# A change to a kernel

A Trainium2 kernel in Tile. Each change is traced through the code before it is run; then its result is given, and at the end why.

## The inputs

From the reference program:

~~~python
D_MODEL = 1024
BATCH = 1
SEQ = 1024
DEPTH = 1
CHUNK = 64
HEAD_DIM = 64
M_HEADS = 4
R_HEADS = 6
W_HEADS = 6
M_WIDTH = M_HEADS * HEAD_DIM
R_WIDTH = R_HEADS * HEAD_DIM
W_WIDTH = W_HEADS * HEAD_DIM
MIX_WIDTH = M_WIDTH + R_WIDTH + W_WIDTH
CONV_WIDTH = 4
W_LORA = 64
A_LORA = 64
G_LORA = 128
D_FF = -(-8 * D_MODEL // (3 * 256)) * 256
M_COLS = 4 * M_WIDTH + 2 * M_HEADS
R_COLS = 4 * R_WIDTH
W_COLS = 3 * W_WIDTH + W_LORA + A_LORA + G_LORA
P_COLS = M_COLS + R_COLS + W_COLS
RMS_EPS = 1e-6
HEAD_LN_EPS = 1e-5
RWKV_LN_EPS = 64e-5
ROPE_BASE = 10000.0
M_INIT = -1e30
kernel_name = "hybrid_mlstm_retention_rwkv7_trunk"
_first_inputs = setup_inputs
_narrow_inputs = setup_inputs
~~~

The reference program's inputs, by name, type and shape:

~~~text
x: float32 [1, 1024, 1024]
w_in: float32 [1, 1024, 3976]
ln1_g: float32 [1, 1024]
ln2_g: float32 [1, 1024]
lnf_g: float32 [1024]
m_conv: float32 [1, 4, 512]
m_b_i: float32 [1, 4]
m_b_f: float32 [1, 4]
m_ln_g: float32 [1, 256]
rw_mu: float32 [1, 1408]
rw_w0: float32 [1, 384]
rw_w_up: float32 [1, 64, 384]
rw_a0: float32 [1, 384]
rw_a_up: float32 [1, 64, 384]
rw_g_up: float32 [1, 128, 384]
rw_k_k: float32 [1, 384]
rw_k_a: float32 [1, 384]
rw_r_k: float32 [1, 384]
rw_ln_g: float32 [1, 384]
rw_ln_b: float32 [1, 384]
w_out: float32 [1, 1024, 1024]
w_gate: float32 [1, 1024, 2816]
w_up: float32 [1, 1024, 2816]
w_down: float32 [1, 2816, 1024]
~~~

## The kernel

This version passes the check below. Parts that the changes do not touch are left out, as marked.

~~~python
import math
from contextlib import ExitStack
import numpy as np
import concourse.bass as bass
import concourse.tile as tile
from concourse import mybir
from concourse._compat import with_exitstack
F32 = mybir.dt.float32
F32R = mybir.dt.float32r
AF = mybir.ActivationFunctionType
ALU = mybir.AluOpType
AX = mybir.AxisListType
PSUM = bass.MemoryType.PSUM
DRAM = bass.MemoryType.DRAM
P = 128
T = 1024
D = 1024
HF = 512
KT = 8
DH = 64
NC64 = 16
D_FF = 2816
FT = D_FF // P
EDEC = math.exp(-0.5)
M_INIT = -1e30
RMS_EPS = 1e-6
VEC = {}
_n = 0
for _name, _w in (
    ("ln1_g", 8), ("ln2_g", 8), ("lnf_g", 8), ("mu", 11), ("w0", 3), ("a0", 3), ("k_k", 3), ("k_a", 3),
    ("r_k", 3), ("ln_g", 3), ("ln_b", 3), ("m_ln_g", 2), ("conv", 16), ("b_i", 1), ("b_f", 1),
):
    VEC[_name] = (_n, _n + _w)
    _n += _w
NVEC = _n
CST = {}
_n = 0
for _name, _w in (
    ("ident", 128), ("bones", 128), ("ind", 2), ("mask_k", 64), ("mask_r", 64), ("reset", 256), ("causal", 128), ("tri", 128),
    ("qdec", 6), ("kdec", 6), ("cdec", 3), ("eps", 16),
):
    CST[_name] = (_n, _n + _w)
    _n += _w
NCST = _n
@with_exitstack
def trunk_kernel(ctx: ExitStack, tc: tile.TileContext, a: dict, out: bass.AP):
    nc = tc.nc
    V, S, G, PE, SY = nc.vector, nc.scalar, nc.gpsimd, nc.tensor, nc.sync
    const = ctx.enter_context(tc.tile_pool(name="const", bufs=1))
    act = ctx.enter_context(tc.tile_pool(name="act", bufs=4))
    dram = ctx.enter_context(tc.tile_pool(name="dram", bufs=1, space=DRAM))
    wp = ctx.enter_context(tc.tile_pool(name="wp", bufs=2))
    ev = ctx.enter_context(tc.tile_pool(name="ev", bufs=4))
    ps_a = ctx.enter_context(tc.tile_pool(name="ps_a", bufs=2, space=PSUM))
    ps_m = ctx.enter_context(tc.tile_pool(name="ps_m", bufs=2, space=PSUM))
    ps_c = ctx.enter_context(tc.tile_pool(name="ps_c", bufs=2, space=PSUM))
    ps_t = ctx.enter_context(tc.tile_pool(name="ps_t", bufs=2, space=PSUM))
    def acc_tile():
        return ps_a.tile([P, HF], F32, name="acc", tag="acc")
    def misc_tile():
        return ps_m.tile([P, HF], F32, name="misc", tag="misc")
    def chain_tile():
        return ps_c.tile([P, HF], F32, name="chain", tag="chain")
    def att_tile():
        return ps_t.tile([P, HF], F32, name="att", tag="att")
    vec = const.tile([P, NVEC], F32, name="vec")
    SY.dma_start(out=vec, in_=a["vec"])
    def vc(name, i=0):
        lo = VEC[name][0] + i
        return vec[:, lo:lo + 1]
    def cc(name):
        lo, hi = CST[name]
        return cst[:, lo:hi]
    def split_hi(hi, src, scale=1.0):
        S.activation(hi, src, AF.Copy, scale=scale)
    def split_lo(lo, src, hi, eng=None):
        (eng or V).tensor_tensor(lo, src, hi.bitcast(F32), ALU.subtract)
    def w_raw(src):
        raw = wp.tile([P, KT, P], F32, name="wraw", tag="wraw")
        SY.dma_start(out=raw, in_=src)
        return raw
    def w_split(raw, eng=None):
        hi = wp.tile([P, 1056], F32R, name="whi", tag="whi")[:, 0:1024].rearrange("p (k c) -> p k c", k=KT)
        lo = wp.tile([P, 1056], F32R, name="wlo", tag="wlo")[:, 0:1024].rearrange("p (k c) -> p k c", k=KT)
        for ks in (slice(0, 4), slice(4, 8)):
            split_hi(hi[:, ks], raw[:, ks])
            split_lo(lo[:, ks], raw[:, ks], hi[:, ks], eng)
        return hi, lo
    def load_w(src, eng=None):
        return w_split(w_raw(src), eng)
    def three(ps, hi, lo, xh, xl):
        for k in range(KT):
            PE.matmul(ps, lhsT=hi[:, k, :], rhs=xh[:, k, :], start=(k == 0), stop=False)
            PE.matmul(ps, lhsT=hi[:, k, :], rhs=xl[:, k, :], start=False, stop=False)
            PE.matmul(ps, lhsT=lo[:, k, :], rhs=xh[:, k, :], start=False, stop=(k == KT - 1))
    def rms_stats(pool, acc, ntt, tag, dst):
        ps = misc_tile()
        for t in range(ntt):
            PE.matmul(ps[:, t:t + 1], lhsT=acc[:, t * P:(t + 1) * P], rhs=ones1, start=True, stop=True)
        ms = pool.tile([P, KT], F32, name="ms", tag=f"ms{tag}")
        V.tensor_scalar(ms[:, :ntt], ps[:, :ntt], 1.0 / D, RMS_EPS, ALU.mult, ALU.add)
        G.tensor_tensor(dst[:, :ntt], ms[:, :ntt], neghalf[:, :ntt], ALU.pow)
    def rms_expand(ps, rstd, t0, n):
        for t in range(n):
            PE.matmul(ps[:, t * P:(t + 1) * P], lhsT=rstd[:, t0 + t:t0 + t + 1].broadcast_to([P, P]),
                      rhs=ident, start=True, stop=True)
    two = (0, 1)
    y_dram = [dram.tile([HF, D], F32, name=f"y_dram{h}", tag=f"y_dram{h}") for h in two]
    gate_dram = [dram.tile([KT, P, HF], F32, name=f"gate_dram{h}", tag=f"gate_dram{h}") for h in two]
    add_dram = [dram.tile([3, P, HF], F32, name=f"add_dram{h}", tag=f"add_dram{h}") for h in two]
    mqk_dram = [dram.tile([4, P, HF], F32, name=f"mqk_dram{h}", tag=f"mqk_dram{h}") for h in two]
    rqk_dram = [dram.tile([6, P, HF], F32, name=f"rqk_dram{h}", tag=f"rqk_dram{h}") for h in two]
    v_dram = [dram.tile([HF, 640], F32, name=f"v_dram{h}", tag=f"v_dram{h}") for h in two]
    GT = const.tile([P, 2, KT, 4], F32, name="GT")
    rstd = const.tile([P, KT], F32, name="rstd_x")
    rdec = const.tile([P, KT, 6], F32, name="rdec")
    RS = const.tile([P, T], F32, name="RS")
    def rows_of(q):
        return slice(q * 64, (q + 1) * 64)
    ph1 = ctx.enter_context(ExitStack())
    sb = ph1.enter_context(tc.tile_pool(name="sb", bufs=1, reuse_waits="tile"))
    at = ph1.enter_context(tc.tile_pool(name="at", bufs=1, reuse_waits="tile"))
    NT = 11
    def tmp(shape=None, name="t"):
        t = sb.tile([P, 520], F32, name=name, tag="t", bufs=NT)
        if shape is None:
            return t[:, 0:HF]
        n = int(np.prod(shape[1:]))
        v = t[:shape[0], 0:n]
        if len(shape) == 3:
            v = v.rearrange("p (a b) -> p a b", b=shape[2])
        return v
    def etmp(n=HF, name="e"):
        return ev.tile([P, 520], F32, name=name, tag="ev")[:, 0:n]
    xh = [act.tile([P, KT, HF], F32R, name="act", tag="act") for _ in two]
    xl = [act.tile([P, KT, HF], F32R, name="act", tag="act") for _ in two]
    raw0 = w_raw(a["w_cm"][0])
    sqa = [tmp(name="sqa") for _ in two]
    cst = const.tile([P, NCST], F32, name="cst")
    for h in range(2):
        sl = slice(h * HF, (h + 1) * HF)
        for k in range(KT):
            xt = etmp(name="xt")
            SY.dma_start(out=xt, in_=a["xT"][:, k, sl])
            S.activation(xh[h][:, k, :], xt, AF.Copy, scale=vc("ln1_g", k))
            V.scalar_tensor_tensor(xl[h][:, k, :], in0=xt, scalar=vc("ln1_g", k),
                                   in1=xh[h][:, k, :].bitcast(F32), op0=ALU.mult, op1=ALU.subtract)
            if k == 0:
                S.activation(sqa[h], xt, AF.Square)
            else:
                sq = tmp(name="sq")
                S.activation(sq, xt, AF.Square)
                G.tensor_tensor(sqa[h], sqa[h], sq, ALU.add)
        if h == 0:
            first_w = w_split(raw0)
            SY.dma_start(out=cst, in_=a["cst"])
    ident = cc("ident")
    neghalf = const.tile([P, 16], F32, name="neghalf")
    G.memset(neghalf, -0.5)
    ones1 = const.tile([P, 1], F32, name="ones1")
    G.memset(ones1, 1.0)
    omu = const.tile([P, 11], F32, name="omu")
    V.tensor_scalar(omu, vec[:, VEC["mu"][0]:VEC["mu"][1]], -1.0, 1.0, ALU.mult, ALU.add)
    hka = const.tile([P, 3], F32, name="hka")
    V.tensor_scalar(hka, vec[:, VEC["k_a"][0]:VEC["k_a"][1]], 0.5, None, ALU.mult)
    oka = const.tile([P, 3], F32, name="oka")
    V.tensor_scalar(oka, vec[:, VEC["k_a"][0]:VEC["k_a"][1]], -0.5, 1.0, ALU.mult, ALU.add)
    hw0 = const.tile([P, 3], F32, name="hw0")
    V.tensor_scalar(hw0, vec[:, VEC["w0"][0]:VEC["w0"][1]], 0.5, None, ALU.mult)
    ha0 = const.tile([P, 3], F32, name="ha0")
    V.tensor_scalar(ha0, vec[:, VEC["a0"][0]:VEC["a0"][1]], 0.5, None, ALU.mult)
    up = sb.tile([P, 384], F32, name="up", tag="up")
    SY.dma_start(out=up, in_=a["wa_up"])
    for h in range(2):
        rms_stats(sb, sqa[h], 4, "a", rstd[:, 4 * h:4 * h + 4])
        ps = misc_tile()
        rms_expand(ps, rstd, 4 * h, 4)
        S.copy(out=RS[:, h * HF:(h + 1) * HF], in_=ps)
    G.tensor_tensor(rdec, rstd.unsqueeze(2).broadcast_to([P, KT, 6]), cc("kdec").unsqueeze(1).broadcast_to([P, KT, 6]),
                    ALU.mult)
    def proj(idx):
        hi, lo = first_w if idx == 0 else load_w(a["w_cm"][idx], G)
        for h in range(2):
            ps = acc_tile()
            three(ps, hi, lo, xh[h], xl[h])
            yield h, ps
    def evict(ps, h, dst):
        V.tensor_tensor(dst, ps, RS[:, h * HF:(h + 1) * HF], ALU.mult)
    def shift_mix(idx, alloc_p, alloc_m):
        carry = sb.tile([P, 1], F32, name="carry", tag="carry", bufs=2)
        for h, ps in proj(idx):
            p = alloc_p()
            if h == 0:
                G.memset(p[:, 0:1], 0.0)
            else:
                G.tensor_copy(p[:, 0:1], carry)
            evict(ps, h, p[:, 1:HF + 1])
            if h == 0:
                G.tensor_copy(carry, p[:, HF:HF + 1])
            m = alloc_m()
            S.activation(m, p[:, 1:HF + 1], AF.Copy, scale=omu[:, idx:idx + 1])
            V.scalar_tensor_tensor(m, in0=p[:, 0:HF], scalar=vc("mu", idx), in1=m, op0=ALU.mult, op1=ALU.add)
            yield h, m
    wa = []
    for h, m in shift_mix(0, lambda: tmp((P, HF + 1), "rp"), lambda: sb.tile([P, HF], F32, name="wa", tag="wa", bufs=2)):
# ... lines 206 to 208 left out
    def rwkv_half(i, h, r, k, v):
        ch = slice(i * P, (i + 1) * P)
        pa = misc_tile()
        PE.matmul(pa, lhsT=up[64:128, ch], rhs=wa[h][64:128, :], start=True, stop=True)
        th = tmp(name="th")
        S.activation(th, pa, AF.Tanh, scale=0.5, bias=ha0[:, i:i + 1])
        kk = tmp(name="kk")
        S.activation(kk, k, AF.Copy, scale=vc("k_k", i))
        t1 = tmp(name="t1")
        S.activation(t1, kk, AF.Square)
        pn = misc_tile()
        for t in range(4):
            PE.matmul(pn[:, 2 * t:2 * t + 2], lhsT=t1[:, t * P:(t + 1) * P], rhs=cc("ind"), start=True, stop=True)
        rn = sb.tile([P, 8], F32, name="rn", tag="rn", bufs=2)
        V.tensor_scalar(rn, pn[:, 0:8], 1e-24, None, ALU.max)
        G.tensor_tensor(rn, rn, neghalf[:, 0:8], ALU.pow)
        S.activation(t1, th, AF.Identity, scale=hka[:, i:i + 1], bias=oka[:, i:i + 1])
        V.tensor_tensor(k, k, t1, ALU.mult)
        V.scalar_tensor_tensor(t1, in0=r, scalar=vc("r_k", i), in1=k, op0=ALU.mult, op1=ALU.mult)
        pw = misc_tile()
        PE.matmul(pw, lhsT=up[0:64, ch], rhs=wa[h][0:64, :], start=True, stop=True)
        cs = tmp(name="cs")
        S.activation(cs, pw, AF.Tanh, scale=0.5, bias=hw0[:, i:i + 1])
        V.tensor_scalar(cs, cs, 0.5, 0.5, ALU.mult, ALU.add)
        for z in (slice(0, 256), slice(256, 512)):
            V.tensor_tensor_scan(cs[:, z], data0=cc("reset"), data1=cs[:, z], initial=0.0, op0=ALU.mult, op1=ALU.add)
        er = tmp((P, 8, 65), "er")
        G.memset(er[:, :, 0:1], 1.0)
        S.activation(er[:, :, 1:65], c3(cs), AF.Exp, scale=-EDEC)
        ek = cs
        S.activation(ek, cs, AF.Exp, scale=EDEC)
        pe = misc_tile()
        for t in range(4):
            for q in range(2):
                PE.matmul(pe[rows_of(q), t * P:(t + 1) * P],
                          lhsT=rn[:, 2 * t + q:2 * t + q + 1].broadcast_to([P, 64]), rhs=ident,
                          start=True, stop=True)
        V.tensor_tensor(kk, kk, pe, ALU.mult)
        V.tensor_scalar(th, th, -0.5, -0.5, ALU.mult, ALU.add)
        V.tensor_tensor(th, th, kk, ALU.mult)
        E = sb.tile([P, 8, 2, 256], F32, name="E", tag="E", bufs=2)
        kb = sb.tile([P, 8, 2, 64], F32, name="kb", tag="kb")
# ... lines 251 to 256 left out
        for q in range(2):
            rows, orow = rows_of(q), rows_of(1 - q)
            for c0 in range(0, 8, 4):
                pgm = misc_tile()
                g4 = pgm.rearrange("p (c x) -> p c x", c=4)
                for c in range(4):
                    PE.matmul(g4[:, c, :], lhsT=kb[rows, c0 + c, :, :].rearrange("p a t -> p (a t)"),
                              rhs=E[rows, c0 + c, q, 128:256], start=True, stop=True)
                cs4 = slice(c0, c0 + 4)
                msk = cc("mask_k").unsqueeze(1).broadcast_to([P, 4, 64])
                V.tensor_tensor(E[orow, cs4, q, 192:256], g4[rows, :, 0:64], msk[rows], ALU.mult)
                V.tensor_tensor(E[orow, cs4, q, 128:192], g4[orow, :, 0:64], msk[orow], ALU.mult)
                V.tensor_tensor(E[:, cs4, q, 64:128], g4[:, :, 64:128],
                                cc("mask_r").unsqueeze(1).broadcast_to([P, 4, 64]), ALU.mult)
        dl = sb.tile([P, 8], F32, name="dl", tag="dl", bufs=3)
        G.tensor_copy(dl, er[:, :, 64])
        inv = rwkv_inverse_issue(i, h, E)
        V.tensor_tensor(kb, kb, er[:, :, 64:65].unsqueeze(3).broadcast_to([P, 8, 2, 64]), ALU.mult)
        for c0 in range(0, 8, 4):
            pt = misc_tile()
            for c in range(4):
                PE.transpose(out=pt[:, c * P:(c + 1) * P], in_=kb[:, c0 + c, :, :].rearrange("p a t -> p (a t)"),
                             identity=ident)
            S.copy(out=E[:, c0:c0 + 4, :, 0:64], in_=pt.rearrange("p (c q d) -> p c q d", c=4, q=2))
        X = sb.tile([P, 8, 2, 64], F32, name="X", tag="X", bufs=2)
        pt = misc_tile()
        for t in range(4):
            PE.transpose(out=pt[:, t * P:(t + 1) * P], in_=v[:, t * P:(t + 1) * P], identity=ident)
        p4 = pt.rearrange("p (t q d) -> p t q d", t=4, q=2)
        S.copy(out=X[64:128, 1::2, 0, :], in_=p4[64:128, :, 0, :])
        S.copy(out=X[0:64, 0::2, 1, :], in_=p4[0:64, :, 1, :])
        V.tensor_copy(X[64:128, 0::2, 0, :], p4[0:64, :, 0, :])
        V.tensor_copy(X[0:64, 1::2, 1, :], p4[64:128, :, 1, :])
        pb = misc_tile()
        PE.matmul(pb, lhsT=cc("bones"), rhs=t1, start=True, stop=True)
        V.tensor_tensor(t1, pb, v, ALU.mult)
        S.activation(t1, t1, AF.Identity, bias=vc("ln_b", i))
        SY.dma_start(out=add_dram[h][i], in_=t1)
        rwkv_inverse(i, h, E, inv)
        return dict(E=E, X=X, dl=dl)
    blk = lambda q, b: slice((1 - q) * 64 + b * 32, (1 - q) * 64 + b * 32 + 32)
    col = lambda b: slice(192 + b * 32, 224 + b * 32)
    def rwkv_inverse_issue(i, h, E):
        ab_d = dram.tile([2, 2, 8, 32, 32], F32, name="ab_d", tag=f"ab_d{i}{h}")
        for q in range(2):
            for b in range(2):
                SY.dma_start(out=ab_d[b, q].rearrange("c s t -> s c t"), in_=E[blk(q, b), :, q, col(b)])
        MN = sb.tile([64, 32, 32], F32, name="MN", tag="MN")
        R = tmp((64, 16, 32), "R")
        for g in range(2):
            SY.dma_start(out=MN[32 * g:32 * g + 32], in_=ab_d.rearrange("b q c s t -> (b q c) s t"))
        return MN, R
    def rwkv_inverse(i, h, E, inv):
        MN, R = inv
        rt = sb.tile([64, 128], F32, name="rtmp", tag="rtmp")
        for g in range(2):
            G.tensor_copy(R[32 * g:32 * g + 32], MN[32 * g:32 * g + 32, g::2, :])
        for u in range(1, 31):
            n, w = (u + 1) // 2, 31 - u
            tv = rt[:, 0:n * w].rearrange("p (s t) -> p s t", t=w)
            V.tensor_tensor(tv, R[:, 0:n, u:u + 1].broadcast_to([64, n, w]),
                            MN[:, u:u + 1, u + 1:32].broadcast_to([64, n, w]), ALU.mult)
            V.tensor_tensor(R[:, 0:n, u + 1:32], R[:, 0:n, u + 1:32], tv, ALU.add)
        r_d = dram.tile([2, 2, 8, 32, 32], F32, name="r_d", tag=f"r_d{i}{h}")
        rf = R.rearrange("p s t -> p (s t)")
        for g in range(2):
            G.memset(rf[32 * g:32 * g + 32, g::34], 1.0)
            SY.dma_start(out=r_d.rearrange("b q c (j g) t -> g (b q c) j t", g=2)[g], in_=R[32 * g:32 * g + 32])
        T11, Q = (tmp(name="tq")[:, z:z + 256].rearrange("p (c t) -> p c t", c=8) for z in (0, 256))
        pq, pr = misc_tile(), misc_tile()
        q3, r3 = (z.rearrange("p (c t) -> p c t", c=16) for z in (pq, pr))
        for q in range(2):
            for b in range(2):
                SY.dma_start(out=E[blk(q, b), :, q, col(b)], in_=r_d[b, q].rearrange("c s t -> s c t"))
            V.transpose(out=T11[blk(q, 0)], in_=E[blk(q, 0), :, q, col(0)])
        for c in range(8):
            for q in range(2):
                PE.matmul(q3[blk(q, 1), c, :], lhsT=E[blk(q, 0), c, q, col(1)], rhs=T11[blk(q, 0), c, :],
                          start=True, stop=True)
        for q in range(2):
            S.copy(out=Q[blk(q, 1)], in_=q3[blk(q, 1), 0:8])
        for c in range(8):
            for q in range(2):
                PE.matmul(r3[blk(q, 0), c, :], lhsT=Q[blk(q, 1), c, :], rhs=E[blk(q, 1), c, q, col(1)],
                          start=True, stop=True)
        for q in range(2):
            S.copy(out=E[blk(q, 0), :, q, col(1)], in_=r3[blk(q, 0), 0:8])
    def rwkv_chain(i, hv):
        st = None
        for h in range(2):
            E, X, dl = (hv[h][n] for n in ("E", "X", "dl"))
            yw = tmp((P, 8, 64), "yw")
            for c in range(8):
                first, last = h == 0 and c == 0, h == 1 and c == 7
                if first:
                    st = sb.tile([P, 64], F32, name="st", tag="st", bufs=2)
                    G.memset(st, 0.0)
                    for q in range(2):
                        G.memset(X[rows_of(q), 0, q, :], 0.0)
                chn = chain_tile()
                pm = sb.tile([P, 64], F32, name="pm", tag="pm", bufs=2)
                for q in range(2):
                    PE.matmul(chn[rows_of(1 - q), 0:64], lhsT=E[:, c, q, 128:192], rhs=X[:, c, q, :],
                              start=True, stop=True)
                V.tensor_copy(pm, chn[:, 0:64])
                for q in range(2):
                    PE.matmul(chn[rows_of(q), 64:128], lhsT=E[rows_of(1 - q), c, q, 192:256], rhs=pm[rows_of(1 - q), :],
                              start=True, stop=True)
                S.copy(out=X[0:64, c, 0, :], in_=chn[0:64, 64:128])
                V.tensor_copy(X[64:128, c, 1, :], chn[64:128, 64:128])
                for q in range(2):
                    if not last:
                        PE.matmul(chn[rows_of(q), 128:192], lhsT=E[:, c, q, 0:64], rhs=X[:, c, q, :], start=True, stop=True)
                if not last:
                    nX, n = (X, c + 1) if c < 7 else (hv[1]["X"], 0)
                    nst = sb.tile([P, 64], F32, name="st", tag="st", bufs=2)
                    for q in range(2):
                        d = rows_of(q)
                        V.scalar_tensor_tensor(nX[d, n, q, :], in0=st[d, :], scalar=dl[d, c:c + 1],
                                               in1=chn[d, 128:192], op0=ALU.mult, op1=ALU.add)
                        G.tensor_copy(nst[d, :], nX[d, n, q, :])
                for q in range(2):
                    d, o = rows_of(q), rows_of(1 - q)
                    PE.matmul(chn[o, 192:256], lhsT=E[:, c, q, 64:128], rhs=X[:, c, q, :], start=True, stop=False)
                    PE.matmul(chn[o, 192:256], lhsT=E[d, c, q, 192:256], rhs=st[d, :], start=False, stop=True)
                S.copy(out=yw[:, c, :], in_=chn[:, 192:256])
                if not last:
                    st = nst
            for q in range(2):
                cl = 640 + (2 * i + q) * 64
                SY.dma_start(out=y_dram[h][:, cl:cl + 64].rearrange("(c t) d -> t c d", t=64), in_=yw[rows_of(1 - q)])
    def rwkv_pair(i):
        rkv = [[m for _, m in shift_mix(j + i, lambda: tmp((P, HF + 1), "rp"), tmp)] for j in (2, 5, 8)]
        rwkv_chain(i, [rwkv_half(i, h, *(z[h] for z in rkv)) for h in range(2)])
    def rwkv_gate():
        gup = at.tile([P, 384], F32, name="gup", tag="ak")
        SY.dma_start(out=gup, in_=a["g_up"])
        for h, s in shift_mix(1, lambda: etmp(HF + 1, "gp"), lambda: etmp(name="sgl")):
            S.activation(s, s, AF.Tanh, scale=0.5)
            V.tensor_scalar(s, s, 0.5, 0.5, ALU.mult, ALU.add)
            for i in range(3):
                pg = att_tile()
                PE.matmul(pg, lhsT=gup[:, i * P:(i + 1) * P], rhs=s, start=True, stop=True)
                g = etmp(name="g")
                S.copy(out=g, in_=pg)
                SY.dma_start(out=gate_dram[h][5 + i], in_=g)
    def mlstm_proj(j):
        prev = None
        for h, ps in proj(11 + j):
# ... lines 406 to 411 left out
            cv = etmp(name="cv")
            S.activation(cv, p[:, 3:HF + 3], AF.Copy, scale=vc("conv", 4 * j + 3))
            for w in range(3):
                V.scalar_tensor_tensor(cv, in0=p[:, w:w + HF], scalar=vc("conv", 4 * j + w), in1=cv,
                                       op0=ALU.mult, op1=ALU.add)
            th = etmp(name="mth")
# ... lines 418 to 422 left out
    def v_proj(g):
        n, c0 = ((264, 0), (256, 264), (128, 520))[g]
        his, los = [], []
        for k0 in (0, 4):
            raw = wp.tile([P, 4, n], F32, name="vraw", tag="wraw")
            SY.dma_start(out=raw, in_=a["w_tm"][:, k0:k0 + 4, c0:c0 + n])
            hi = wp.tile([P, 1056], F32R, name="vhi", tag="whi")[:, 0:4 * n].rearrange("p (k c) -> p k c", k=4)
            lo = wp.tile([P, 1056], F32R, name="vlo", tag="wlo")[:, 0:4 * n].rearrange("p (k c) -> p k c", k=4)
# ... lines 431 to 434 left out
        for t in range(KT):
# ... lines 436 to 447 left out
            else:
                nh, h0 = n // 64, 4 * (g - 1)
                V.tensor_tensor(vt.rearrange("p (h d) -> p h d", d=64), o.rearrange("p (h d) -> p h d", d=64),
                                rdec[:, t, h0:h0 + nh].unsqueeze(2).broadcast_to([P, nh, 64]), ALU.mult)
                SY.dma_start(out=v_dram[h][ts, 256 * g:256 * g + n], in_=vt)
    def ret_proj(j):
        for h, ps in proj(15 + j):
            x = etmp(name="rx")
            evict(ps, h, x)
            SY.dma_start(out=rqk_dram[h][j], in_=x)
    def gate_proj(j):
        for h, ps in proj(21 + j):
            x = etmp(name="gx")
            evict(ps, h, x)
            th = etmp(name="gth")
            S.activation(th, x, AF.Tanh, scale=0.5)
            V.tensor_scalar(th, th, 0.5, 0.5, ALU.mult, ALU.add)
            if j < 2:
                V.tensor_scalar(th, th, vc("m_ln_g", j), None, ALU.mult)
            else:
                V.tensor_tensor(th, th, x, ALU.mult)
            SY.dma_start(out=gate_dram[h][j], in_=th)
    mg = {}
    def aq_tile(name):
        return at.tile([P, 768], F32, name=name, tag="aq", bufs=2)
    def aw_tile(name):
        return at.tile([P, 768], F32, name=name, tag="aw", bufs=2)
    def av_tile(name):
        return at.tile([P, 384], F32, name=name, tag="av", bufs=2)
    def mlstm_gates():
        lanes = aq_tile("gl")[0:32].rearrange("p (n t) -> p n t", n=6)
        ones, gi, gf, t0, t1, gg = (lanes[:, n] for n in range(6))
        G.memset(ones, 1.0)
        pt = att_tile()
        for w in range(2):
            PE.transpose(out=pt[0:32, w * P:(w + 1) * P], in_=GT[:, w].rearrange("p c h -> p (c h)"), identity=ident)
        V.tensor_scalar(gi, pt[0:32, 0:P], vc("b_i")[0:32], None, ALU.add)
        V.tensor_scalar(gf, pt[0:32, P:2 * P], vc("b_f")[0:32], None, ALU.add)
        V.scalar_tensor_tensor(t0, in0=gf, scalar=-1.0, in1=gf, op0=ALU.mult, op1=ALU.min)
        S.activation(t0, t0, AF.Exp)
        S.activation(t0, t0, AF.Ln, bias=1.0)
        V.scalar_tensor_tensor(t0, in0=gf, scalar=0.0, in1=t0, op0=ALU.min, op1=ALU.subtract)
        V.tensor_tensor_scan(gf, data0=ones, data1=t0, initial=0.0, op0=ALU.mult, op1=ALU.add)
        V.tensor_tensor(gg, gi, gf, ALU.subtract)
        V.tensor_tensor_scan(t1, data0=ones, data1=gg, initial=M_INIT, op0=ALU.mult, op1=ALU.max)
        bl_d = dram.tile([2, 32], F32, name="bl_d", tag="bl_d")
        SY.dma_start(out=bl_d[0].unsqueeze(1), in_=t1[:, P - 1:P])
        SY.dma_start(out=bl_d[1].unsqueeze(1), in_=gf[:, P - 1:P])
        m2 = at.tile([4, 2, 8], F32, name="m2", tag="m2")
        for w in range(2):
            SY.dma_start(out=m2[:, w], in_=bl_d[w].rearrange("(c h) -> h c", h=4))
        mp = at.tile([4, 9], F32, name="mp4", tag="mp4")
        G.memset(mp[:, 0:1], M_INIT)
        V.tensor_tensor_scan(mp[:, 1:9], data0=m2[:, 0], data1=m2[:, 1], initial=M_INIT, op0=ALU.max, op1=ALU.add)
        mp_d = dram.tile([32], F32, name="mp_d", tag="mp_d")
        SY.dma_start(out=mp_d.rearrange("(c h) -> h c", h=4), in_=mp[:, 0:8])
        mpl = at.tile([32, 1], F32, name="mpl", tag="mpl")
        SY.dma_start(out=mpl, in_=mp_d.unsqueeze(1))
        V.tensor_scalar(t1, t1, mpl, None, ALU.max)
        ng = at.tile([32, 1], F32, name="ngl", tag="ngl")
        V.tensor_scalar(ng, t1[:, P - 1:P], -1.0, None, ALU.mult)
        g_d = dram.tile([32, P], F32, name="g_d", tag="g_d")
        SY.dma_start(out=g_d, in_=t1)
        V.tensor_tensor(gf, gf, t1, ALU.add)
        S.activation(gf, gf, AF.Exp, scale=-1.0)
        S.activation(gi, t1, AF.Exp, scale=-1.0, bias=mpl)
        S.activation(t0, gg, AF.Exp, bias=ng)
        V.tensor_scalar(t0, t0, 0.125, None, ALU.mult)
        dec = at.tile([32, 1], F32, name="dec", tag="dec")
        S.activation(dec, mpl, AF.Exp, bias=ng)
        d_d = dram.tile([32], F32, name="d_d", tag="d_d")
        SY.dma_start(out=d_d.unsqueeze(1), in_=dec)
        decr = at.tile([P, 8, 2], F32, name="decr", tag="decr")
        dv = d_d.rearrange("(c p q) -> q c p", q=2, p=2)
        for q in range(2):
            SY.dma_start(out=decr[rows_of(q)], in_=dv[q].unsqueeze(0).broadcast_to([64, 8, 2]))
        tok = at.tile([P, 4, 8, 4], F32, name="gtok", tag="gtok")
        pt = att_tile()
        for w, z in enumerate((gg, gf, gi, t0)):
            PE.transpose(out=pt[:, w * 32:(w + 1) * 32], in_=z, identity=ident[0:32, 0:32])
        S.copy(out=tok, in_=pt[:, 0:P].rearrange("p (w c h) -> p w c h", w=4, c=8))
        mg.update(g_d=g_d, decr=decr, gs=tok[:, 0], emr=tok[:, 1], iw=tok[:, 2], sw=tok[:, 3])
    CS, RR = {}, {}
    def chunk_of(c):
        return c // 4, slice((c % 4) * P, (c % 4) * P + P)
    def mlstm_chunk(c):
        h2, sl = chunk_of(c)
        mq = aq_tile("mq")[:, 0:512].rearrange("p (k t) -> p k t", k=4)
        SY.dma_start(out=mq, in_=mqk_dram[h2][:, :, sl].rearrange("k p t -> p k t"))
        MV = av_tile("MV")[:, 0:260].rearrange("p (h d) -> p h d", h=4)
        G.memset(MV[:, :, 64:65], 1.0)
        SY.dma_start(out=MV[:, :, 0:64], in_=v_dram[h2][sl, 0:256].rearrange("p (h d) -> p h d", d=64))
        w = aw_tile("grep")[:, 0:512].rearrange("p (h t) -> p h t", h=4)
        SY.dma_start(out=w, in_=mg["g_d"][4 * c:4 * c + 4, :].unsqueeze(0).broadcast_to([P, 4, P]))
        G.tensor_tensor(w, w, cc("causal").unsqueeze(1).broadcast_to([P, 4, P]), ALU.add)
        for h in range(4):
            S.activation(w[:, h, :], w[:, h, :], AF.Exp, scale=-1.0, bias=mg["gs"][:, c, h:h + 1])
        hh = at.tile([P, 4, 65], F32, name="hh", tag="hh")
        y = at.tile([P, 4, 64], F32, name="my", tag="ay", bufs=1)
        for q in range(2):
            rows = rows_of(q)
            pss = att_tile()
            for p in range(2):
                PE.matmul(pss[:, p * P:(p + 1) * P], lhsT=mq[rows, 2 + p, :], rhs=mq[rows, p, :], start=True, stop=True)
            wq = w[:, q::2, :]
            V.scalar_tensor_tensor(wq, in0=pss[:, 0:256].rearrange("p (a b) -> p a b", a=2), scalar=0.125, in1=wq,
                                   op0=ALU.mult, op1=ALU.mult)
            po = att_tile()
            p4 = po[:, 0:260].rearrange("p (w a e) -> p w a e", w=2, a=2)
            for p in range(2):
                PE.matmul(p4[:, 0, p, :], lhsT=w[:, 2 * p + q, :], rhs=MV[:, 2 * p + q, :], start=True, stop=True)
                if c:
                    PE.matmul(p4[:, 1, p, :], lhsT=mq[rows, p, :], rhs=CS["t"][rows, p, :], start=True, stop=True)
            dst = hh[:, q::2, :]
            if c:
                V.tensor_tensor(dst, p4[:, 1], mg["iw"][:, c, q::2].unsqueeze(2).broadcast_to([P, 2, 65]), ALU.mult)
                V.tensor_tensor(dst, dst, p4[:, 0], ALU.add)
            else:
                V.tensor_copy(dst, p4[:, 0])
        dn = at.tile([P, 4], F32, name="dn", tag="dn", bufs=2)
        V.scalar_tensor_tensor(dn, in0=hh[:, :, 64], scalar=-1.0, in1=hh[:, :, 64], op0=ALU.mult, op1=ALU.max)
        V.tensor_tensor(dn, dn, mg["emr"][:, c, :], ALU.max)
        V.reciprocal(dn, dn)
        V.tensor_tensor(y, hh[:, :, 0:64], dn.unsqueeze(2).broadcast_to([P, 4, 64]), ALU.mult)
        SY.dma_start(out=y_dram[h2][sl, 0:256], in_=y.rearrange("p h d -> p (h d)"))
        if c == KT - 1:
            return
        pk = att_tile()
        for p in range(2):
            PE.transpose(out=pk[:, p * P:(p + 1) * P], in_=mq[:, 2 + p, :], identity=ident)
        ks = at.tile([P, 384], F32, name="mks", tag="ak")[:, 0:256].rearrange("p (h d) -> p h d", d=64)
        V.tensor_tensor(ks, pk[:, 0:256].rearrange("p (h d) -> p h d", d=64),
                        mg["sw"][:, c, :].unsqueeze(2).broadcast_to([P, 4, 64]), ALU.mult)
        pc = att_tile()
        p3 = pc[:, 0:130].rearrange("p (a e) -> p a e", a=2)
        for p in range(2):
            for q in range(2):
                PE.matmul(p3[rows_of(q), p, :], lhsT=ks[:, 2 * p + q, :], rhs=MV[:, 2 * p + q, :], start=True, stop=True)
        nw = at.tile([P, 2, 65], F32, name="CS", tag="CS", bufs=2)
        if c == 0:
# ... lines 588 to 593 left out
    def ret_chunk(c):
        h2, sl = chunk_of(c)
        rq = aq_tile("rq")[:, 0:768].rearrange("p (k t) -> p k t", k=6)
        rs = aw_tile("rs")[:, 0:768].rearrange("p (k t) -> p k t", k=6)
        rot = at.tile([P, 2, P], F32, name="rot", tag="rot")
        SY.dma_start(out=rot, in_=a["rot"][:, :, c * P:(c + 1) * P])
        src = rqk_dram[h2][:, :, sl].rearrange("k p t -> p k t")
        SY.dma_start(out=rq, in_=src)
        for b in range(4):
            SY.dma_start(out=rs[b * 32:(b + 1) * 32], in_=src[(b ^ 1) * 32:(b ^ 1) * 32 + 32])
        RV = av_tile("RV")
        SY.dma_start(out=RV, in_=v_dram[h2][sl, 256:640])
        G.tensor_tensor(rs, rs, rot[:, 1:2, :].broadcast_to([P, 6, P]), ALU.mult)
        V.tensor_tensor(rq, rq, rot[:, 0:1, :].broadcast_to([P, 6, P]), ALU.mult)
        V.tensor_tensor(rq, rq, rs, ALU.add)
        sw = aw_tile("rsw")[:, 0:768].rearrange("p (q a t) -> p q a t", q=2, a=3)
        y = at.tile([P, 6, 64], F32, name="ry", tag="ay", bufs=1)
        for q in range(2):
            rows = rows_of(q)
            pss = att_tile()
            for p in range(3):
                PE.matmul(pss[:, p * P:(p + 1) * P], lhsT=rq[rows, 3 + p, :], rhs=rq[rows, p, :], start=True, stop=True)
            V.tensor_tensor(sw[:, q], pss[:, 0:384].rearrange("p (a j) -> p a j", a=3),
                            cc("tri").unsqueeze(1).broadcast_to([P, 3, P]), ALU.mult)
            po = att_tile()
            p3 = po[:, 0:192].rearrange("p (a e) -> p a e", a=3)
            for p in range(3):
                hd = 2 * p + q
                PE.matmul(p3[:, p, :], lhsT=sw[:, q, p, :], rhs=RV[:, hd * 64:hd * 64 + 64], start=True, stop=(c == 0))
                if c:
                    PE.matmul(p3[:, p, :], lhsT=rq[rows, p, :], rhs=RR["t"][rows, p, :], start=False, stop=True)
            V.tensor_tensor(y[:, q::2, :], p3, cc("qdec")[:, q::2].unsqueeze(2).broadcast_to([P, 3, 64]), ALU.mult)
        SY.dma_start(out=y_dram[h2][sl, 256:640], in_=y.rearrange("p h d -> p (h d)"))
        if c == KT - 1:
            return
        pk = att_tile()
        for p in range(3):
            PE.transpose(out=pk[:, p * P:(p + 1) * P], in_=rq[:, 3 + p, :], identity=ident)
        ks = at.tile([P, 384], F32, name="rks", tag="ak")
        S.copy(out=ks, in_=pk[:, 0:384])
        pr = att_tile()
        p3 = pr[:, 0:192].rearrange("p (a e) -> p a e", a=3)
        for p in range(3):
            for q in range(2):
                hd = slice((2 * p + q) * 64, (2 * p + q) * 64 + 64)
                PE.matmul(p3[rows_of(q), p, :], lhsT=ks[:, hd], rhs=RV[:, hd], start=True, stop=True)
        nw = at.tile([P, 3, 64], F32, name="RR", tag="RR", bufs=2)
        if c:
            V.tensor_tensor(nw, p3, RR["t"], ALU.add)
            G.tensor_tensor(nw, nw, cc("cdec").unsqueeze(2).broadcast_to([P, 3, 64]), ALU.mult)
        else:
            V.tensor_tensor(nw, p3, cc("cdec").unsqueeze(2).broadcast_to([P, 3, 64]), ALU.mult)
        RR["t"] = nw
    def head_norms(t, yh, yl):
        h2, sl = chunk_of(t)
        add = av_tile("add").rearrange("p (k t) -> p k t", k=3)
        SY.dma_start(out=add, in_=add_dram[h2][:, :, sl].rearrange("k p t -> p k t"))
        for j in range(2):
            y = tmp((P, 8, 64), "y")
            SY.dma_start(out=y, in_=y_dram[h2][sl, j * HF:(j + 1) * HF].rearrange("p (h d) -> p h d", d=64))
            gate = etmp(name="gate").rearrange("p (k t) -> p k t", k=4)
            SY.dma_start(out=gate, in_=gate_dram[h2][4 * j:4 * j + 4, :, sl].rearrange("k p t -> p k t"))
            mean = at.tile([P, 8], F32, name="mean", tag="mean", bufs=2)
            V.tensor_reduce(mean, y, AX.X, ALU.add)
            V.tensor_scalar(mean, mean, 1.0 / 64, None, ALU.mult)
            V.tensor_tensor(y, y, mean.unsqueeze(2).broadcast_to([P, 8, 64]), ALU.subtract)
            sq = tmp((P, 8, 64), "ysq")
            S.activation(sq, y, AF.Square)
            var = at.tile([P, 8], F32, name="var", tag="var", bufs=2)
            V.tensor_reduce(var, sq, AX.X, ALU.add)
            V.scalar_tensor_tensor(var, in0=var, scalar=1.0 / 64, in1=cc("eps")[:, 8 * j:8 * j + 8], op0=ALU.mult, op1=ALU.add)
            G.tensor_tensor(var, var, neghalf[:, 0:8], ALU.pow)
            V.tensor_tensor(y, y, var.unsqueeze(2).broadcast_to([P, 8, 64]), ALU.mult)
            pt = att_tile()
            for k in range(4):
                PE.transpose(out=pt[:, k * P:(k + 1) * P], in_=y[:, 2 * k:2 * k + 2, :].rearrange("p a d -> p (a d)"), identity=ident)
            p3 = pt.rearrange("p (k t) -> p k t", k=4)
            yt = tmp((P, 4, P), "yt")
            if j == 0:
                V.tensor_tensor(yt, p3, gate, ALU.mult)
            else:
                V.tensor_tensor(yt[:, 0, :], p3[:, 0], gate[:, 0, :], ALU.mult)
                for i in range(3):
                    V.scalar_tensor_tensor(yt[:, 1 + i, :], in0=p3[:, 1 + i], scalar=vc("ln_g", i), in1=add[:, i, :],
                                           op0=ALU.mult, op1=ALU.add)
                G.tensor_tensor(yt[:, 1:4, :], yt[:, 1:4, :], gate[:, 1:4, :], ALU.mult)
            ks = slice(4 * j, 4 * j + 4)
            split_hi(yh[:, ks, sl], yt)
            split_lo(yl[:, ks, sl], yt, yh[:, ks, sl])
    rwkv_pair(0)
    v_proj(0)
# ... lines 685 to 703 left out
    for h in range(2):
        yT.append([act.tile([P, KT, HF], F32R, name="act", tag="act") for _ in two])
# ... lines 706 to 709 left out
    x2p = ctx.enter_context(tc.tile_pool(name="x2p", bufs=1, reuse_waits="tile"))
    x2 = [x2p.tile([P, KT, HF], F32, name=f"x2_{h}", tag=f"x2_{h}") for h in range(2)]
    with ExitStack() as ph2b:
        sb = ph2b.enter_context(tc.tile_pool(name="sb2b", bufs=1, reuse_waits="tile"))
        for h in range(2):
# ... lines 715 to 721 left out
            sqa = sb.tile([P, HF], F32, name="sqa2", tag="sqa2")
            for k in range(KT):
                if k == 0:
                    S.activation(sqa, x2[h][:, k, :], AF.Square)
                else:
                    sq = sb.tile([P, HF], F32, name="sq2", tag="sq2", bufs=2)
                    S.activation(sq, x2[h][:, k, :], AF.Square)
                    V.tensor_tensor(sqa, sqa, sq, ALU.add)
            rs = sb.tile([P, 4], F32, name="rsb", tag="rsb")
            rms_stats(sb, sqa, 4, "b", rs)
            pr = misc_tile()
            rms_expand(pr, rs, 0, 4)
            hh_ = act.tile([P, KT, HF], F32R, name="act", tag="act")
            hl_ = act.tile([P, KT, HF], F32R, name="act", tag="act")
            for k in range(KT):
                t = sb.tile([P, HF], F32, name="h2t", tag="sq2", bufs=2)
                V.scalar_tensor_tensor(t, in0=x2[h][:, k, :], scalar=vc("ln2_g", k), in1=pr, op0=ALU.mult, op1=ALU.mult)
                split_hi(hh_[:, k, :], t)
                split_lo(hl_[:, k, :], t, hh_[:, k, :])
            h2h.append(hh_)
            h2l.append(hl_)
    with ExitStack() as ph3:
        sb = ph3.enter_context(tc.tile_pool(name="sb3", bufs=2, reuse_waits="tile"))
        GRP = 2
        for f0 in range(0, FT, GRP):
            ah, al, dh, dl = [], [], [], []
            for f in range(f0, f0 + GRP):
                wg = load_w(a["w_gate"][f])
                wu = load_w(a["w_up"][f])
                a_h = sb.tile([P, 2, HF], F32R, name="a_h", tag="a_h", bufs=4)
                a_l = sb.tile([P, 2, HF], F32R, name="a_l", tag="a_l", bufs=4)
# ... lines 753 to 764 left out
                d_h = sb.tile([P, KT, P], F32R, name="d_h", tag="d_h", bufs=3)
                d_l = sb.tile([P, KT, P], F32R, name="d_l", tag="d_l", bufs=3)
# ... lines 767 to 778 left out
        for h in range(2):
            sqa = sb.tile([P, HF], F32, name="sqa3", tag="sqa3", bufs=1)
# ... lines 781 to 787 left out
            rs = sb.tile([P, 4], F32, name="rsc", tag="rsc")
# ... lines 789 to 798 left out
    def put(name, val):
        lo, hi = CST[name]
        c[:, lo:hi] = np.asarray(val, f).reshape(P, hi - lo)
# ... lines 802 to 819 left out
    rot = np.stack([np.concatenate([cos] * 4), np.concatenate([-sin, sin, -sin, sin])], axis=1)
    return c, np.ascontiguousarray(rot, f)
def _layout(inp):
# ... lines 823 to 826 left out
    def tiles(cols):
        return w[:, cols].reshape(KT, P, -1).transpose(1, 0, 2)
# ... lines 829 to 845 left out
    def put(name, val):
        lo, hi = VEC[name]
        vec[:, lo:hi] = val
# ... lines 849 to 858 left out
    vec[0:32, VEC["b_i"][0]] = np.tile(g["m_b_i"][0], 8)
    vec[0:32, VEC["b_f"][0]] = np.tile(g["m_b_f"][0], 8)
# ... lines 861 to 863 left out
def kernel(**inputs):
# ... lines 865 to 869 left out
    for name, v in ar.items():
        arrays[f"in_{name}"] = v
        aps[name] = nc.dram_tensor(f"in_{name}", v.shape, mybir.dt.from_np(v.dtype), kind="ExternalInput").ap()
    o = nc.dram_tensor("out_T", (D, T), F32, kind="ExternalOutput").ap()
# ... lines 874 to 878 left out
~~~

## The check

Each version is built for the chip and then run in the instruction-level simulator with its race detector on. The run must end, and the outputs must be finite and agree with the reference within bounds. A version can fail by a data race, a semaphore race, a deadlock, NaN or inf, wrong values, a read of memory that it has not written, or a refusal by the build. The simulator fills memory that was never written with NaN and refuses most reads of bytes that still belong to an earlier tile. Tile gives a tile its slot at its first write; tiles of one tag take their slots in the order in which the code first writes them, while other ready work may be reordered; a deadlock over slots is found when the kernel is built.

## Change 1, to the kernel above

~~~diff
--- before.py
+++ after.py
@@ -120,7 +120,7 @@
     ph1 = ctx.enter_context(ExitStack())
     sb = ph1.enter_context(tc.tile_pool(name="sb", bufs=1, reuse_waits="tile"))
     at = ph1.enter_context(tc.tile_pool(name="at", bufs=1, reuse_waits="tile"))
-    NT = 11
+    NT = 10
     def tmp(shape=None, name="t"):
         t = sb.tile([P, 520], F32, name=name, tag="t", bufs=NT)
         if shape is None:
@@ -225,6 +225,11 @@
         S.activation(t1, th, AF.Identity, scale=hka[:, i:i + 1], bias=oka[:, i:i + 1])
         V.tensor_tensor(k, k, t1, ALU.mult)
         V.scalar_tensor_tensor(t1, in0=r, scalar=vc("r_k", i), in1=k, op0=ALU.mult, op1=ALU.mult)
+        pb = misc_tile()
+        PE.matmul(pb, lhsT=cc("bones"), rhs=t1, start=True, stop=True)
+        V.tensor_tensor(t1, pb, v, ALU.mult)
+        S.activation(t1, t1, AF.Identity, bias=vc("ln_b", i))
+        SY.dma_start(out=add_dram[h][i], in_=t1)
         pw = misc_tile()
         PE.matmul(pw, lhsT=up[0:64, ch], rhs=wa[h][0:64, :], start=True, stop=True)
         cs = tmp(name="cs")
@@ -287,13 +292,7 @@
         S.copy(out=X[0:64, 0::2, 1, :], in_=p4[0:64, :, 1, :])
         V.tensor_copy(X[64:128, 0::2, 0, :], p4[0:64, :, 0, :])
         V.tensor_copy(X[0:64, 1::2, 1, :], p4[64:128, :, 1, :])
-        pb = misc_tile()
-        PE.matmul(pb, lhsT=cc("bones"), rhs=t1, start=True, stop=True)
-        V.tensor_tensor(t1, pb, v, ALU.mult)
-        S.activation(t1, t1, AF.Identity, bias=vc("ln_b", i))
-        SY.dma_start(out=add_dram[h][i], in_=t1)
-        rwkv_inverse(i, h, E, inv)
-        return dict(E=E, X=X, dl=dl)
+        return dict(E=E, X=X, dl=dl, inv=inv)
     blk = lambda q, b: slice((1 - q) * 64 + b * 32, (1 - q) * 64 + b * 32 + 32)
     col = lambda b: slice(192 + b * 32, 224 + b * 32)
     def rwkv_inverse_issue(i, h, E):
@@ -301,8 +300,8 @@
         for q in range(2):
             for b in range(2):
                 SY.dma_start(out=ab_d[b, q].rearrange("c s t -> s c t"), in_=E[blk(q, b), :, q, col(b)])
-        MN = sb.tile([64, 32, 32], F32, name="MN", tag="MN")
-        R = tmp((64, 16, 32), "R")
+        MN = sb.tile([64, 32, 32], F32, name="MN", tag="MN", bufs=1)
+        R = sb.tile([64, 16, 32], F32, name="R", tag="inv", bufs=2)
         for g in range(2):
             SY.dma_start(out=MN[32 * g:32 * g + 32], in_=ab_d.rearrange("b q c s t -> (b q c) s t"))
         return MN, R
@@ -322,7 +321,8 @@
         for g in range(2):
             G.memset(rf[32 * g:32 * g + 32, g::34], 1.0)
             SY.dma_start(out=r_d.rearrange("b q c (j g) t -> g (b q c) j t", g=2)[g], in_=R[32 * g:32 * g + 32])
-        T11, Q = (tmp(name="tq")[:, z:z + 256].rearrange("p (c t) -> p c t", c=8) for z in (0, 256))
+        tq = sb.tile([P, HF], F32, name="tq", tag="inv", bufs=2)
+        T11, Q = (tq[:, z:z + 256].rearrange("p (c t) -> p c t", c=8) for z in (0, 256))
         pq, pr = misc_tile(), misc_tile()
         q3, r3 = (z.rearrange("p (c t) -> p c t", c=16) for z in (pq, pr))
         for q in range(2):
@@ -345,7 +345,7 @@
         st = None
         for h in range(2):
             E, X, dl = (hv[h][n] for n in ("E", "X", "dl"))
-            yw = tmp((P, 8, 64), "yw")
+            yw = sb.tile([P, 8, 64], F32, name="yw", tag="inv", bufs=2)
             for c in range(8):
                 first, last = h == 0 and c == 0, h == 1 and c == 7
                 if first:
@@ -387,7 +387,10 @@
                 SY.dma_start(out=y_dram[h][:, cl:cl + 64].rearrange("(c t) d -> t c d", t=64), in_=yw[rows_of(1 - q)])
     def rwkv_pair(i):
         rkv = [[m for _, m in shift_mix(j + i, lambda: tmp((P, HF + 1), "rp"), tmp)] for j in (2, 5, 8)]
-        rwkv_chain(i, [rwkv_half(i, h, *(z[h] for z in rkv)) for h in range(2)])
+        hv = [rwkv_half(i, h, *(z[h] for z in rkv)) for h in range(2)]
+        for h in range(2):
+            rwkv_inverse(i, h, hv[h]["E"], hv[h]["inv"])
+        rwkv_chain(i, hv)
     def rwkv_gate():
         gup = at.tile([P, 384], F32, name="gup", tag="ak")
         SY.dma_start(out=gup, in_=a["g_up"])
@@ -542,8 +545,8 @@
         G.tensor_tensor(w, w, cc("causal").unsqueeze(1).broadcast_to([P, 4, P]), ALU.add)
         for h in range(4):
             S.activation(w[:, h, :], w[:, h, :], AF.Exp, scale=-1.0, bias=mg["gs"][:, c, h:h + 1])
-        hh = at.tile([P, 4, 65], F32, name="hh", tag="hh")
-        y = at.tile([P, 4, 64], F32, name="my", tag="ay", bufs=1)
+        hh = at.tile([P, 384], F32, name="hh", tag="ay")[:, 0:260].rearrange("p (h d) -> p h d", h=4)
+        y = hh[:, :, 0:64]
         for q in range(2):
             rows = rows_of(q)
             pss = att_tile()
@@ -568,8 +571,8 @@
         V.scalar_tensor_tensor(dn, in0=hh[:, :, 64], scalar=-1.0, in1=hh[:, :, 64], op0=ALU.mult, op1=ALU.max)
         V.tensor_tensor(dn, dn, mg["emr"][:, c, :], ALU.max)
         V.reciprocal(dn, dn)
-        V.tensor_tensor(y, hh[:, :, 0:64], dn.unsqueeze(2).broadcast_to([P, 4, 64]), ALU.mult)
-        SY.dma_start(out=y_dram[h2][sl, 0:256], in_=y.rearrange("p h d -> p (h d)"))
+        V.tensor_tensor(y, y, dn.unsqueeze(2).broadcast_to([P, 4, 64]), ALU.mult)
+        SY.dma_start(out=y_dram[h2][sl, 0:256].rearrange("p (h d) -> p h d", d=64), in_=y)
         if c == KT - 1:
             return
         pk = att_tile()
@@ -607,7 +610,7 @@
         V.tensor_tensor(rq, rq, rot[:, 0:1, :].broadcast_to([P, 6, P]), ALU.mult)
         V.tensor_tensor(rq, rq, rs, ALU.add)
         sw = aw_tile("rsw")[:, 0:768].rearrange("p (q a t) -> p q a t", q=2, a=3)
-        y = at.tile([P, 6, 64], F32, name="ry", tag="ay", bufs=1)
+        y = at.tile([P, 6, 64], F32, name="ry", tag="ay")
         for q in range(2):
             rows = rows_of(q)
             pss = att_tile()
~~~

### Trace

**Step 1. The hunks in order.**
- `NT` 11 to 10: ring size of tag "t".
- `rwkv_half`: the `pb` block (one misc PSUM tile, `t1`, `v`, DMA to `add_dram`) moves ahead of `pw`.
- End of `rwkv_half`: the `rwkv_inverse` call goes and `inv` is returned in the dict.
- `rwkv_inverse_issue`: `MN` states `bufs=1`; `R` moves from tag "t" to tag "inv", two slots.
- `rwkv_inverse`: `tq` moves to "inv"; `T11` and `Q` are its halves.
- `rwkv_chain`: `yw` moves to "inv".
- `rwkv_pair`: both halves run, then both inverses, then the chain.
- `mlstm_chunk`: `hh` becomes 260 columns of a [P, 384] tile of tag "ay"; `y` is a view of it, normalised in place; the DMA shapes change.
- `ret_chunk`: `ry` drops `bufs=1`; the pool default is 1.

**Step 2. Does tag "t" with 10 slots hold one pair?** `shift_mix` for j = 2, 5, 8 leaves six `m` tiles: r, k, v for each h. The `rp` tiles end at their reads. Half 0 adds `th` (7), `kk` (8), `t1` (9), `cs` (10). `er` is first written by `G.memset(er[:, :, 0:1], 1.0)` and would be the eleventh. Now `t1` ends at `SY.dma_start(out=add_dram[h][i], in_=t1)`, above `cs`. That chain needs `pb`, `v` and `vec`, and nothing from `cs` or `er`. So `er` takes the slot of `t1` and the peak is exactly 10. In half 1, r0 and k0 are finished; even with v0 and `er` of half 0 alive, the count is 3 + 5 + 2 = 10, with `t1` able to end early as well. `R`, `tq` and `yw` no longer draw on this ring.

**Step 3. Does moving `pb` change a value?** `t1` is written by `V.scalar_tensor_tensor(t1, in0=r, ... in1=k ...)` immediately before, after k has been rescaled. The matmul reads that. `V.tensor_tensor(t1, pb, v, ALU.mult)` overwrites it after PE's read, a WAR dependency that Tile tracks. VectorE has one PSUM input and one SBUF input. `v` was written by `shift_mix`. The lines between (251 to 256 of the old file) are left out; no printed line changes `v` or needs the old `t1` later. The misc order becomes pa, pn, pb, pw, pe, each evacuated without needing a later misc tile, so two slots suffice.

**Step 4. Can `MN` with one slot lock up?** The code writes MN0 by DMA in half 0, then MN1 by DMA in half 1, before `rwkv_inverse(i, 0, ...)` has read MN0. So the MN1 write waits for the release of MN0. What does that release need? It needs `G.tensor_copy(R[...], MN[...])` and the VectorE loop u = 1 to 30. At u = 1, n = 1 and w = 29... this product is corrected: w = 31 - 1 = 30. At u = 15, n = 8 and w = 16, 128 elements, exactly the width of `rtmp`. At u = 30, n = 15 and w = 1. These operations read MN0, R0 and `rt` only.

Does any of them wait for MN1? `ab_d{i}{h}` has its own tag per half. The rest of half 1 after the issue (kb scaling, transposes, X copies) uses E, kb, X and misc, none fed by MN1. MN1 is read only in inverse 1.

What if the sync queue stops at the MN1 load? The later sync DMAs of inverse 0 (`r_d`, E reload) come after MN0's last reader, so MN0 is still freed. Hence even each engine's program order contains no cycle. The scheduler must trace on past the waiting load to the inverse 0 operations; these are ready work and may be reordered. Across pairs, MN0 of i = 1 waits for MN1 of i = 0, already past. No cycle is formed.

**Step 5. Order in the "inv" ring.** `R` gets its slot at the copy in `rwkv_inverse`, not in the issue. First writes are R0, tq0, R1, tq1, yw0, yw1. R0 takes A, tq0 takes B. R1 needs A: R0's last reader is its DMA to `r_d`, independent of R1. tq1 needs A or B: R1 ends at its DMA to `r_d`, and tq0 ends with the matmuls reading `Q`. yw0 follows R1's end and yw1 follows tq1's end. In the next pair R0 follows yw0's DMA. Every wait points backward.

**Step 6. Are the bytes of R, tq and yw written before they are read?** `R` is filled by two copies over partitions 0 to 31 and 32 to 63, all 16 by 32 elements. `T11[blk(q, 0)]` is written by `V.transpose` and read on the same block; `Q[blk(q, 1)]` comes from `S.copy` out of `q3`. `yw[:, c, :]` is written for c = 0 to 7 before its DMAs. The shapes equal the old views.

**Step 7. Does the chain see inverted E?** `rwkv_pair` runs inverses 0 and 1 before `rwkv_chain`. E has two slots, holding E0 and E1 until the chain reads them, as X does. The postponed inverse writes `E[..., 192:256]`, while the S copy in the half writes columns 0:64. The chain's first matmul takes 128:192 and the next takes 192:256, after the rewrite.

**Step 8. `hh` in place.** For c = 0, q = 0 and 1 write `hh[:, q::2, :]`, covering heads 0 to 3 and all 65 columns. `dn` reads column 64; then `V.tensor_tensor(y, y, dn...)` reads and writes equal addresses in columns 0 to 63, so column 64 survives. Equal in and out addresses are not the partial overlap that the Trainium skill warns about for two-port modes, and two-tensor operations have no such mode. The DMA pairs [128, 4, 64] of stride 65 with the rearranged DRAM view of the same shape. `ay` has one slot shared with `ry`; each tile ends at its own DMA in its chunk. Lines 588 to 593 are left out; nothing printed after the DMA reads `hh`.

**Step 9. Space in ph1, bytes per partition, rounded to 32.**
- const: 320 + 3744 + 256 + 32 + 192 + 4096 + 64 + 32 + 64 + 128 = 8928.
- act: 65536. wp: 6 × 4224 = 25344. ev: 8320.
- sb: t 20800, up 1536, carry 64, wa 4096, rn 64, E 32768, kb 4096, dl 96, X 8192, MN 4096, rtmp 512, inv 4096, st 512, pm 512, ms 32 = 81472.
- at: aq, aw, av 15360, ak 1536, ay 1536, rot 1024, small tiles 864, CS 1088, RR 1536, mean and var 128 = 23072.

The sum is 212672 against about 212,800, so only about 150 bytes remain. The change adds 4096 - 2080 - 1056 = 960. Folding `hh` into `ay` is what keeps it inside. Small tiles in the left-out parts may take some of that margin; that cannot be settled from the printed lines, and the printed sum fits.

**Step 10. Weighing.** No printed line shows a race, an unwritten read or a changed value. The riskiest access is the MN1 load into the sole MN slot ahead of MN0's readers; it closes because `V.tensor_tensor(tv, R..., MN...)` of inverse 0 needs nothing behind that load. The next risk is this small margin, which would be a build refusal. The forecast is that the version passes.

Verdict before the run: it passes the check (chance of passing: 72 in 100).

### Result

The version passed the check.

## Why change 1 passed

A near version deadlocked:

~~~text
DeadlockException: Deadlock detected!
Tile MV_4263 (needed by I-4264, InstMemset from kernel.py::541) is waiting for a slot of tag 'av' of pool 'at' (bufs=2); all of that tag's slots are held by MV_4162, MV_4209.
Tile rot_5482 (needed by I-5483, InstDMACopy from kernel.py::602) is waiting for a slot of tag 'rot' (without tag= or offset=, a tile's tag is its name) of pool 'at' (bufs=1); all of that tag's slots are held by rot_5430.
Tile er_582 (needed by I-583, InstMemset from kernel.py::236) is waiting for a slot of tag 't' of pool 'sb' (bufs=10); all of that tag's slots are held by cs_577, kk_560, t1_562, t_378, t_409, t_450, t_481, t_522, t_553, th_558.
[cut]
~~~

From that version to this one:

~~~diff
--- before.py
+++ after.py
@@ -226,4 +226,9 @@
         V.tensor_tensor(k, k, t1, ALU.mult)
         V.scalar_tensor_tensor(t1, in0=r, scalar=vc("r_k", i), in1=k, op0=ALU.mult, op1=ALU.mult)
+        pb = misc_tile()
+        PE.matmul(pb, lhsT=cc("bones"), rhs=t1, start=True, stop=True)
+        V.tensor_tensor(t1, pb, v, ALU.mult)
+        S.activation(t1, t1, AF.Identity, bias=vc("ln_b", i))
+        SY.dma_start(out=add_dram[h][i], in_=t1)
         pw = misc_tile()
         PE.matmul(pw, lhsT=up[0:64, ch], rhs=wa[h][0:64, :], start=True, stop=True)
@@ -288,9 +293,4 @@
         V.tensor_copy(X[64:128, 0::2, 0, :], p4[0:64, :, 0, :])
         V.tensor_copy(X[0:64, 1::2, 1, :], p4[64:128, :, 1, :])
-        pb = misc_tile()
-        PE.matmul(pb, lhsT=cc("bones"), rhs=t1, start=True, stop=True)
-        V.tensor_tensor(t1, pb, v, ALU.mult)
-        S.activation(t1, t1, AF.Identity, bias=vc("ln_b", i))
-        SY.dma_start(out=add_dram[h][i], in_=t1)
         return dict(E=E, X=X, dl=dl, inv=inv)
     blk = lambda q, b: slice((1 - q) * 64 + b * 32, (1 - q) * 64 + b * 32 + 32)
~~~

The tight place is the ten-slot ring of tag "t". When `G.memset(er[:, :, 0:1], 1.0)` comes up, the six `m` tiles of r, k and v for both halves are live, and so are `th`, `kk` and `cs`. That is nine, so `er` fits only if `t1` has ended. The moved block ends it before `cs`: `pb`, the product with `v`, the bias, then `SY.dma_start(out=add_dram[h][i], in_=t1)`. None of these needs `cs` or `er`.

The near version ran that block at the end of the half. Its message lists the ten holders `cs_577`, `kk_560`, `t1_562`, six `t_` tiles and `th_558`, with `er_582` waiting. `t1` could not end early there. `pb` takes a misc slot, and tiles of one tag are first written in code order. Earlier misc tiles receive transposes of `kb`, which `V.tensor_tensor(kb, kb, er[...]...)` has scaled. So `t1` waited for `pb`, `pb` for those tiles, and they for `er`. The first-write rule is the checker's stated one; the holders come from the message.

The `MV_4263` and `rot_5482` entries are likely knock-on waits: the message names their holders too, but the lines that differ touch neither tag 'av' nor tag 'rot', and the repaired version passed. The single `MN` slot also holds, because the inverse of half 0 reads `MN` without needing the second load.

The trace in hindsight. The forecast was right. Step 2 decided it, counting nine other live tiles beside `t1` and finding the DMA that ends it; the near version's ten holders confirm the count. Step 10 ranks the `MN` load as the riskiest access, while the near version broke on the `er` slot that step 2 had closed. Step 9's total recounts to 212672 of about 212,800 bytes, about 150 spare. The pass settles, for the build, the doubt about small tiles in left-out parts and the waits over `MN` and "inv". Steps 2, 3, 8 and 9 touch left-out lines. No second fault was named. Behaviour on a chip: not run.

To carry over. When a tag's slot count is cut, list the tiles live at each first write and check that no access, read or write, of the tile to be freed itself depends, also through another tag's first-write order, on the tile that waits.
